# A change to a kernel

A Trainium2 kernel in Tile for eight cores. Each change is traced through the code before it is run; then its result is given, and at the end why.

## The inputs

From the reference program:

~~~python
D_MODEL = 1024
BATCH = 1
SEQ = 1024
DEPTH = 1
PLE_DIM = 256
D_MIX = D_MODEL
GDN_HEADS = 4
GDN_DK = 128
GDN_DV = 128
GDN_QK_W = GDN_HEADS * GDN_DK
GDN_V_W = GDN_HEADS * GDN_DV
GDN_CONV = 4
GDN_CHUNK = 64
CONF_CH = D_MIX - GDN_V_W
CONF_WIDTH = 31
N_GROUPS = 8
EXPERTS_PER_GROUP = 8
N_EXPERTS = N_GROUPS * EXPERTS_PER_GROUP
TOP_K = 2
D_EXPERT = 256
MOE_BLOCK = 128
EPS = 1e-6
IN_COLS = 2 * GDN_QK_W + 2 * GDN_V_W + 2 * GDN_HEADS + 2 * CONF_CH
kernel_name = 'hybrid_gdn_conformer_hmoe_block'
_drawn_inputs = setup_float32
def setup_float32(seed: int = 0) -> dict:
    key = jax.random.key(0)
    ks = jax.random.split(key, 24)
    f32 = jnp.float32
    def nrm(k, shape, scale):
        return jax.random.normal(k, shape, f32) * scale
    def gain(k, shape):
        return 1.0 + 0.05 * jax.random.normal(k, shape, f32)
    dt = jnp.exp(jax.random.uniform(ks[5], (DEPTH, GDN_HEADS), f32, np.log(1e-3), np.log(1e-1)))
    return {
        'x': nrm(ks[0], (BATCH, SEQ, D_MODEL), 1.0),
        'p': nrm(ks[1], (DEPTH, BATCH, SEQ, PLE_DIM), 1.0),
        'g_mix': gain(ks[2], (DEPTH, D_MODEL)),
        'w_in': nrm(ks[3], (DEPTH, D_MODEL, IN_COLS), D_MODEL ** -0.5),
        'w_conv_qkv': nrm(ks[4], (DEPTH, GDN_CONV, 2 * GDN_QK_W + GDN_V_W), GDN_CONV ** -0.5),
        'a_log': jnp.log(jax.random.uniform(ks[6], (DEPTH, GDN_HEADS), f32, 1.0, 16.0)),
        'dt_bias': dt + jnp.log(-jnp.expm1(-dt)),
        'g_gdn_out': gain(ks[7], (DEPTH, GDN_DV)),
        'b_glu': nrm(ks[8], (DEPTH, 2 * CONF_CH), 0.02),
        'w_conv_dw': nrm(ks[9], (DEPTH, CONF_WIDTH, CONF_CH), CONF_WIDTH ** -0.5),
        'b_conv_dw': nrm(ks[10], (DEPTH, CONF_CH), 0.02),
        'ln_conv_g': gain(ks[11], (DEPTH, CONF_CH)),
        'ln_conv_b': nrm(ks[12], (DEPTH, CONF_CH), 0.02),
        'w_out': nrm(ks[13], (DEPTH, D_MIX, D_MODEL), D_MIX ** -0.5),
        'g_moe': gain(ks[14], (DEPTH, D_MODEL)),
        'w_group_router': nrm(ks[15], (DEPTH, D_MODEL, N_GROUPS), D_MODEL ** -0.5),
        'w_expert_router': nrm(ks[16], (DEPTH, D_MODEL, N_EXPERTS), D_MODEL ** -0.5),
        'w_up': nrm(ks[17], (DEPTH, N_EXPERTS, D_MODEL, 2 * D_EXPERT), D_MODEL ** -0.5),
        'w_down': nrm(ks[18], (DEPTH, N_EXPERTS, D_EXPERT, D_MODEL), D_EXPERT ** -0.5),
        'g_ple': gain(ks[19], (DEPTH, D_MODEL)),
        'w_ple_gate': nrm(ks[20], (DEPTH, D_MODEL, D_MODEL), D_MODEL ** -0.5),
        'w_ple_proj': nrm(ks[21], (DEPTH, PLE_DIM, D_MODEL), PLE_DIM ** -0.5),
        'g_final': gain(ks[22], (D_MODEL,)),
    }
def setup_float32(seed=0):
    import zlib
    import numpy as np
    out = dict(_drawn_inputs(seed))
    spreads = {}
    factors = {'b_glu': 3.714, 'ln_conv_b': 4.496, 'g_ple': 6.908}
    for name, (base, spread) in spreads.items():
        noise = np.random.default_rng([zlib.crc32(name.encode()), seed]).standard_normal(out[name].shape)
        drawn = base * np.exp(spread * noise) if base else spread * noise
        out[name] = __import__('jax').numpy.asarray(drawn.astype(out[name].dtype))
    for name, factor in factors.items():
        out[name] = (out[name] * factor).astype(out[name].dtype)
    return out
def setup_inputs():
    return {k: jnp.asarray(v).astype(jnp.bfloat16) for k, v in setup_float32(0).items()}
~~~

## The kernel

This version passes the check below. Parts that the changes do not touch are left out, as marked.

~~~python
import math
import concourse.bass as bass
from concourse import mybir
from concourse.masks import make_identity
from concourse.libnrt import PhysicalAddress, get_dma_mask_from_physical, logical_to_physical_core_id
A = mybir.AluOpType
F = mybir.ActivationFunctionType
X = mybir.AxisListType
f32 = mybir.dt.float32
bf = mybir.dt.bfloat16
u32 = mybir.dt.uint32
ALL = [list(range(8))]
EPS = 1e-6
# ... lines 14 to 20 left out
def kernel(tc, ins, outs):
    nc = tc.nc
    out = outs[0]
    V, S, G, T = nc.vector, nc.scalar, nc.gpsimd, nc.tensor
# ... lines 25 to 30 left out
    vhd = V.snap(vpid // 2)
# ... lines 32 to 34 left out
    with P0c as P0, PSc as PS:
        def ps(tag="ps"):
            return PS.tile([128, 512], f32, name=tag, tag=tag, bufs=5 if tag == "ps" else 3)
        def psb(tag="ps"):
            return PS.tile([128, 1024], bf, name=tag + "b", tag=tag, bufs=5 if tag == "ps" else 3)
        def a2a(o, i, pat="R P S F -> S P R F", rep=False):
            with tc.collective(replica_groups=ALL, shared_outs=[o], sems=1) as cc:
                (recv,) = cc.sems
                if rep:
                    inc = cc.remote_dma_broadcast_einops(o, i, remote_sem=recv, repeat=pat)
                else:
                    inc = cc.remote_dma_broadcast_einops(o, i, remote_sem=recv, rearrange=pat)
                cc.wait_inc(recv, inc, acquire=[o])
# ... lines 48 to 52 left out
        xo = t("xo", [128, 1024])
        po = t("po", [128, 256])
        mixc = t("mixc", [128, 8, 64])
        mixg = t("mixg", [128, 8, 64])
        ident = t("ident", [128, 128])
        vT = t("vT", [128, 24], f32)
        gmoe, gple = vT[:, 0:8], vT[:, 8:16]
        epsc = t("epsc", [128, 1], f32)
# ... lines 61 to 65 left out
        mhalf = t("mhalf", [128, 8], f32)
# ... lines 67 to 72 left out
        q1 = lambda n, s, d=bf: P1.tile(s, d, name=n)
        f2 = lambda n: P1.tile([128, 512], f32, name=n, tag="f2", bufs=4)
        PEc = tc.sbuf_pool(name="pe", bufs=1, side="right")
        PE_ = PEc.__enter__()
        qe = lambda n, s, d=bf: PE_.tile(s, d, name=n)
        wo = q1("wo", [128, 8, 1024])
        xm = PE_.tile([128, 4, 1024], bf, name="xm", tag="xmdw")
        xh = qe("xh", [32, 1024])
        wi = qe("wi", [128, 6, 8, 128])
        wba = qe("wba", [128, 8, 8])
# ... lines 83 to 86 left out
        al4 = q1("al4", [128, 4])
# ... lines 88 to 95 left out
        S.dma_start(out=vA[0:8, :], in_=ins["g_mix"][0].rearrange("(k p) -> k p", p=128))
        for i in range(4):
            nc.sync.dma_start(out=xm[:, i, :], in_=x[bass.ds(j * 512 + 128 * i, 128), :])
        S.dma_start(out=wba[:], in_=wik[:, :, 2048:2056])
        S.dma_start(out=al4[:], in_=ins["a_log"][:, :].broadcast_to([128, 4]))
        S.dma_start(out=dt4[:], in_=ins["dt_bias"][:, :].broadcast_to([128, 4]))
        nc.sync.dma_start(out=xh[:], in_=x[bass.ds(j * 480, 32), :])
        ldw(0)
        nc.sync.dma_start(
# ... lines 105 to 111 stand in the diff
        for a in range(2):
            nc.sync.dma_start(out=vB[26 + a : 27 + a, :], in_=ins["b_glu"][:, bass.ds(hd * 128 + 512 * a, 128)])
# ... lines 114 to 135 left out
        sel4 = q1("sel4", [128, 64])
# ... lines 137 to 143 left out
        onef = q1("onef", [128, 128], f32)
# ... lines 145 to 148 left out
        jcol = q1("jcol", [128, 1], f32)
        V.tensor_copy(jcol[:], two[:, bass.ds(vj, 1)])
        ss = q1("ss", [128, 8], f32)
        V.memset(ss[:], 1024.0)
        gA = qe("gA", [128, 20], f32)
        pv = psb("pf")
        T.transpose(pv[:, 0:8], vA[0:8, :], ident[0:8, 0:8])
        V.tensor_copy(gA[:, 0:8], pv[:, 0:8])
        n1 = qe("n1", [128, 8, 544])
        jk_ = lambda: P1.tile([128, 1024], bf, name="junk", tag="f2", bufs=4)
        def tr_x(src, P, c0, w):
            pt = psb()
            for k in range(8):
                T.transpose(pt[:, k * 128 : k * 128 + w], src[:, k * 128 : k * 128 + 128], ident[0:P, 0:P])
            V.tensor_tensor(
                n1[:, :, c0 : c0 + w],
                pt[:].rearrange("p (k t) -> p k t", k=8)[:, :, 0:w],
                gA[:, 0:8].unsqueeze(2).broadcast_to([128, 8, w]),
# ... lines 167 to 198 stand in the diff
        sel(t3, [[64, 2], [1, 64]], A.is_ge, 0, -1)
        sel(t3, [[-64, 2], [0, 64]], A.is_ge, 0, 1)
# ... lines 201 to 219 left out
        for li in range(6):
# ... lines 221 to 226 left out
        oc = q1("oc", [128, 128])
# ... lines 228 to 236 left out
        kT, qT = kq[:, 0, :], kq[:, 1, :]
        vt = q1("vt", [128, 512])
        dq = qe("dq", [128, 12, 128])
        ba = q1("ba", [128, 4, 8], f32)
        sc = q1("sc", [128, 64], f32)
        bet, y, ay, g = sc[:, 0:4], sc[:, 4:8], sc[:, 8:12], sc[:, 12:16]
        eg = sc[:, 24:40]
        sk, br2, sq, ngc = sc[:, 40:44], sc[:, 44:48], sc[:, 48:52], sc[:, 52:56]
# ... lines 245 to 247 left out
        Dm = q1("Dm", [128, 512], f32)
        Dm3 = Dm[:].rearrange("p (i c) -> p i c", i=4)
        LT = q1("LT", [128, 4, 128])
        qkT = q1("qkT", [128, 4, 128])
        Tm = q1("Tm", [128, 4, 128])
        Um = q1("Um", [128, 4, 128])
        Mb = q1("Mb", [128, 6, 4, 128])
        nP = q1("nP", [128, 4, 128])
        vk = q1("vk", [128, 4, 256])
        kd = q1("kd", [128, 2, 4, 128])
        dg = q1("dg", [128, 8, 128])
        vB2 = qe("vB2", [128, 4], f32)
        vCT = qe("vCT", [128, 32], f32)
        bcv, ggo, bu, bgh = vB2[:, 0:1], vB2[:, 1:2], vB2[:, 2:3], vB2[:, 3:4]
# ... lines 262 to 264 left out
        fz = lambda n: P1.tile([128, 512], f32, name=n, tag="fz", bufs=3)
# ... lines 266 to 279 left out
        cT = q1("cT", [128, 8, 64])
        uw = q1("uw", [128, 4, 256])
# ... lines 282 to 285 left out
        Qd = q1("Qd", [128, 512])
        Qe = q1("Qe", [128, 512])
        Yt = q1("Yt", [128, 512])
        zs = q1("zs", [128, 512])
# ... lines 290 to 296 left out
        V.memset(e128[:], 16.0 * 128.0 * EPS)
        exc = tc.collective(replica_groups=ALL, shared_outs=[Sall[:], mixc[:], mixg[:]], sems=3)
# ... lines 299 to 314 stand in the diff
                    if k == 0:
                        tile[0] = ps("pf" if b else "ps")
                    T.matmul(tile[0][:, 0:272], lhsT=wi[:, b, k, :], rhs=n1[:, k, c], start=(k == 0), stop=(k == 7))
                return [(1, lambda k=k: one(k)) for k in range(8)]
            def rawev(b, hf, tile):
                c = slice(272 * hf, 272 * hf + 272)
                return lambda: V.tensor_tensor(raw[:, b, c], tile[0][:, 0:272], R[:, c], A.mult)
            pcs = {}
            def conv4m(b, i):
                if i == 0:
                    pcs[b] = ps("pf" if b else "ps")
                db = [1, 0, 2][b]
                T.matmul(pcs[b][:], lhsT=dq[:, 3 * i + db, :], rhs=raw[:, b, 29 + i : 29 + i + 512], start=(i == 0), stop=(i == 3))
            ths = {}
            def conv4t(b):
                ths[b] = f2("th")
                S.activation(ths[b][:], pcs[b][:], F.Tanh, scale=0.5)
# ... lines 332 to 417 stand in the diff
            conv4t(0)
            V.tensor_scalar(bet, bet, 0.5, 0.5, A.mult, A.add)
            pD = ps()
            for i in range(4):
# ... lines 422 to 436 stand in the diff
            for i in range(4):
                T.matmul(pG[:, 128 * i : 128 * i + 128], lhsT=kT[:, 128 * i : 128 * i + 128], rhs=kT[:, 128 * i : 128 * i + 128], start=True, stop=True)
            ptk = psb("pf")
            for i in range(4):
                T.transpose(ptk[:, 128 * i : 128 * i + 128], kT[:, 128 * i : 128 * i + 128], ident[:])
# ... lines 442 to 450 stand in the diff
            V.tensor_scalar(sk, pk[:, 0:4], 4 * EPS, None, A.add)
# ... lines 452 to 458 stand in the diff
                    V.scalar_tensor_tensor(LT[:, i, :], pG[:, 128 * i : 128 * i + 128], br2[:, i : i + 1], Dm3[:, i, :], A.mult, A.mult)
                lmb = lambda li: lm[:, li, :].unsqueeze(1).broadcast_to([128, 2, 128])
# ... lines 461 to 518 stand in the diff
                    V.tensor_copy(vT[:], pvb[:, 0:24])
                    V.tensor_copy(vB2[:], pvb[:, 24:28])
# ... lines 521 to 548 stand in the diff
                    T.matmul(pU[:, 0:256], lhsT=Um[:, i, :], rhs=vk[:, i, :], start=True, stop=True)
                    if i % 2:
                        S.activation(uw[:, i, :], pU[:, 0:256], F.Copy, scale=br2[:, i : i + 1])
# ... lines 552 to 558 stand in the diff
                        i = 2 * gp + m
                        T.matmul(pA[:, 128 * m : 128 * m + 128], lhsT=uw[:, i, 128:256], rhs=kd[:, h, i, :], start=False, stop=(m == 1), skip_group_check=True)
                    dst = AT[:, h, 2 * gp : 2 * gp + 2, :].rearrange("p i c -> p (i c)")
                    if h:
# ... lines 563 to 573 stand in the diff
                pks[n] = ps()
                T.matmul(pks[n][:, 0:128], lhsT=kd[:, h, i, :], rhs=uw[:, i, 0:128], start=True, stop=(n == 0))
            def xfm(n):
                i, h = n // 2, n % 2
                pX1 = ps()
# ... lines 579 to 596 stand in the diff
                T.matmul(pks[n][:, 0:128], lhsT=AT[:, h, i, :], rhs=Xp[:, n, :], start=False, stop=True)
                S.activation(Xp[:, n + 1, :], pks[n][:, 0:128], F.Copy)
# ... lines 599 to 695 stand in the diff
        PW = PWc.__enter__()
        wd[0] = PW.tile([128, 8, 2, 1024], bf, name="wd")
        G.tensor_copy(wd[0][0:1, 0:4, 0, 0:1], mixg[0:1, 0:4, 0:1])
# ... lines 699 to 713 stand in the diff
            st = q2_("st", [128, 24], f32)
# ... lines 715 to 741 left out
            def build_O(q):
                src = ps_[:].rearrange("p (c i) -> p c i", c=8)[:, :, 2 * q : 2 * q + 2]
# ... lines 744 to 762 left out
            ptp = psb("pf")
# ... lines 764 to 769 left out
            pz2 = [ps("pf"), ps("pf")]
# ... lines 771 to 797 left out
            with tc.collective(replica_groups=ALL, shared_outs=[r[:] for r in Xr], sems=4) as cc:
                incs = []
                for q in range(4):
# ... lines 801 to 814 left out
                    incs.append(cc.remote_dma_broadcast_einops(Xr[q][:].rearrange("p r k f -> p r (k f)"), Xs[:].rearrange("p r k f -> p r (k f)"), remote_sem=cc.sems[q], rearrange="R P S F -> S P R F"))
                for q in range(4):
                    cc.wait_inc(cc.sems[q], incs[q], acquire=[Xr[q][:]])
# ... lines 818 to 824 left out
            pc2 = [ps("pf"), ps("pf")]
# ... lines 826 to 922 left out
                pct = ps("pf")
# ... lines 924 to 953 left out
            pwm2 = ps("pf")
# ... lines 955 to 983 left out
            pwm3 = ps("pf")
# ... lines 985 to 1004 left out
            of = P2.tile([128, 1024], bf, name="of", tag="xrof")
            oa = [P2.tile([128, 8, 256], bf, name="oa%d" % n, tag="xs", bufs=4) for n in range(4)]
            with tc.collective(replica_groups=ALL, shared_outs=[o[:] for o in oa], sems=4) as cc:
# ... lines 1008 to 1010 left out
                for arm in tc.SwitchCoreId([mybir.EngineType.Pool]):
# ... lines 1012 to 1015 left out
                    for n in range(4):
                        cc.remote_dma(
                            oa[n][:, rank, :], of[:, 256 * n : 256 * n + 256],
                            remote_sem=cc.sems[n], pid=d0.pnc, routing_id=d0.rid, dma_engine_mask=masks[rank],
                        )
                    if rank == 0:
                        for n in range(4):
                            cc.wait_inc(cc.sems[n], sum(m.bit_count() for m in masks), acquire=[oa[n][:]])
# ... lines 1024 to 1030 left out
~~~

## The check

Each version is built for the chip and then run in the instruction-level simulator with its race detector on. The run must end, and the outputs must be finite and agree with the reference within bounds. A version can fail by a data race, a semaphore race, a deadlock, NaN or inf, wrong values, a read of memory that it has not written, or a refusal by the build. The simulator fills memory that was never written with NaN and refuses most reads of bytes that still belong to an earlier tile. Tile gives a tile its slot at its first write; tiles of one tag take their slots in the order in which the code first writes them, while other ready work may be reordered; a deadlock over slots is found when the kernel is built.

## Change 1, to the kernel above

~~~diff
--- before.py
+++ after.py
@@ -105,7 +105,7 @@
             out=vA[8:20, :],
             in_=ins["w_conv_qkv"][0].rearrange("i (b c) -> (i b) c", b=3)[:, bass.ds(hd * 128, 128)],
         )
-        for b in range(1, 6):
+        for b in (2, 4, 3, 1, 5):
             ldw(b)
         nc.sync.dma_start(out=vB[24:25, :], in_=ins["b_conv_dw"][:, :])
         nc.sync.dma_start(out=vB[25:26, :], in_=ins["g_gdn_out"][:, :])
@@ -167,32 +167,16 @@
                 A.mult,
             )
         for i in range(4):
+            if i == 3:
+                tr_x(xh[:], 32, 0, 32)
             tr_x(xm[:, i, :], 128, 32 + 128 * i, 128)
             S.activation(jk_()[:, :], xm[:, i, :], F.Square, accum_out=ss[:, i : i + 1])
-        tr_x(xh[:], 32, 0, 32)
         S.activation(jk_()[0:32, :], xh[:], F.Square, accum_out=ss[0:32, 4:5])
-        pba = ps("pf")
-        for i in range(4):
-            for k in range(8):
-                T.matmul(pba[:, 8 * i : 8 * i + 8], lhsT=n1[:, k, 32 + 128 * i : 160 + 128 * i], rhs=wba[:, k, :], start=(k == 0), stop=(k == 7))
         rs = q1("rs", [128, 8], f32)
-        S.activation(rs[:], ss[:], F.Ln, bias=epsc[:], scale=1.0 / 1024)
-        S.activation(rs[:], rs[:], F.Exp, scale=-0.5)
-        V.tensor_tensor(rs[:, 4:5], rs[:, 4:5], jcol[:], A.mult)
         dR_ = f2("dR")
         dR = dR_[:].rearrange("p (i c) -> p i c", i=4)
         dRh = qe("dRh", [32, 32], f32)
-        for i in range(4):
-            V.tensor_scalar(dR[:, i, :], ident[:], rs[:, i : i + 1], None, A.mult)
-        V.tensor_scalar(dRh[:], ident[0:32, 0:32], rs[0:32, 4:5], None, A.mult)
         R = qe("R", [128, 544], f32)
-        pR = ps("pf")
-        for i in range(4):
-            T.matmul(pR[:, 128 * i : 128 * i + 128], lhsT=onef[:], rhs=dR[:, i, :], start=True, stop=True)
-        pRh = ps("pf")
-        T.matmul(pRh[:, 0:32], lhsT=onef[0:32, :], rhs=dRh[:], start=True, stop=True)
-        S.activation(R[:, 32:544], pR[:], F.Copy)
-        S.activation(R[:, 0:32], pRh[:, 0:32], F.Copy)
         tri = q1("tri", [128, 128])
         G.memset(tri[:], 1.0)
         t3 = tri[:].rearrange("p (b c) -> p b c", b=2)
@@ -299,16 +283,35 @@
         cc = exc.__enter__()
         with tc.manual_schedule(engines={mybir.EngineType.PE, mybir.EngineType.DVE, mybir.EngineType.Activation}):
             class Fill:
-                def __init__(self, items):
-                    self.items, self.pos = items, 0
+                def __init__(self):
+                    self.items, self.pos, self.q, self.done = [], 0, [], set()
                 def take(self, n):
                     while self.pos < len(self.items):
-                        kind, fn = self.items[self.pos]
-                        if kind and n <= 0:
+                        w, fn = self.items[self.pos]
+                        if w and n <= 0:
                             return
-                        n -= kind
+                        n -= w
+                        self.pos += 1
                         fn()
-                        self.pos += 1
+                def slot(self, n=1):
+                    for _ in range(n):
+                        if self.q:
+                            name, fn = self.q.pop(0)
+                            fn()
+                            self.done.add(name)
+                def need(self, name):
+                    while name not in self.done:
+                        if self.q:
+                            self.slot()
+                        else:
+                            assert self.pos < len(self.items), name
+                            self.take(1)
+                def group(self, mms, parts, after=()):
+                    for x in after:
+                        self.items.append((0, lambda x=x: self.need(x)))
+                    self.items += mms
+                    self.items.append((0, lambda: self.q.extend(parts)))
+            FL = Fill()
             def mm8(b, hf, tile):
                 c = slice(272 * hf, 272 * hf + 272)
                 def one(k):
@@ -332,86 +335,130 @@
             def conv4v(b):
                 dst = vt[:] if b == 2 else kq[:, b, :]
                 V.scalar_tensor_tensor(dst, ths[b][:], 1.0, pcs[b][:], A.add, A.mult)
-            pvq = psb("pf")
+            pba = ps("pf")
+            pwx = ps()
+            def baproj(i):
+                for k in range(8):
+                    T.matmul(pba[:, 8 * i : 8 * i + 8], lhsT=n1[:, k, 32 + 128 * i : 160 + 128 * i], rhs=wba[:, k, :], start=(k == 0), stop=(k == 7))
+            def warm(n, w=512):
+                for _ in range(n):
+                    T.matmul(pwx[:, 0:w], lhsT=ident[:], rhs=xm[:, 0, 0:w], start=True, stop=True)
+            warm(2)
+            baproj(0)
+            warm(2)
+            baproj(1)
+            warm(3)
+            pvq = psb()
             T.transpose(pvq[:, 0:20], vA[0:20, :], ident[0:20, 0:20])
-            V.tensor_tensor(ba[:], pba[:, 0:32].rearrange("p (i c) -> p i c", c=8), rs[:, 0:4].unsqueeze(2).broadcast_to([128, 4, 8]), A.mult)
+            baproj(2)
+            warm(1)
             V.tensor_copy(gA[:, 8:20], pvq[:, 8:20])
-            for db in (1, 0, 2):
+            for db in (1, 2, 0):
                 G.tensor_tensor(
                     dq[:].rearrange("p (i b) c -> p b i c", b=3)[:, db],
                     ident[:].unsqueeze(1).broadcast_to([128, 4, 128]),
                     gA[:, 8:20].rearrange("p (i b) -> p b i", b=3)[:, db].unsqueeze(2).broadcast_to([128, 4, 128]),
                     A.mult,
                 )
+            tk = [[None], [None]]
+            for kind, fn in mm8(0, 0, tk[0]):
+                fn()
+            baproj(3)
             S.activation(al4[:], al4[:], F.Exp)
+            S.activation(rs[:], ss[:], F.Ln, bias=epsc[:], scale=1.0 / 1024)
+            S.activation(rs[:], rs[:], F.Exp, scale=-0.5)
+            for i in range(2):
+                S.activation(dR[:, i, :], ident[:], F.Copy, scale=rs[:, i : i + 1])
             V.tensor_copy(sc[:, 20:21], dt4[:, bass.ds(vhd, 1)])
+            V.tensor_copy(sc[:, 21:22], al4[:, bass.ds(vhd, 1)])
+            V.tensor_tensor(rs[:, 4:5], rs[:, 4:5], jcol[:], A.mult)
+            for i in (2, 3):
+                V.tensor_scalar(dR[:, i, :], ident[:], rs[:, i : i + 1], None, A.mult)
+            V.tensor_scalar(dRh[:], ident[0:32, 0:32], rs[0:32, 4:5], None, A.mult)
+            pR, pRh = ps("pf"), ps("pf")
+            for i in range(4):
+                T.matmul(pR[:, 128 * i : 128 * i + 128], lhsT=onef[:], rhs=dR[:, i, :], start=True, stop=True)
+            T.matmul(pRh[:, 0:32], lhsT=onef[0:32, :], rhs=dRh[:], start=True, stop=True)
+            V.tensor_tensor(ba[:], pba[:, 0:32].rearrange("p (i c) -> p i c", c=8), rs[:, 0:4].unsqueeze(2).broadcast_to([128, 4, 8]), A.mult)
             V.tensor_scalar(y.unsqueeze(2), ba[:, :, bass.ds(vhd + 4, 1)], sc[:, 20:21], None, A.add)
             V.scalar_tensor_tensor(ay, y, -1.0, y, A.mult, A.max)
             S.activation(ay, ay, F.Exp, scale=-1.0)
             S.activation(ay, ay, F.Ln, bias=1.0)
+            S.activation(R[:, 32:544], pR[:], F.Copy)
+            S.activation(R[:, 0:32], pRh[:, 0:32], F.Copy)
+            S.preload_act_table_set("exp_and_others")
             V.tensor_copy(bet.unsqueeze(2), ba[:, :, bass.ds(vhd, 1)])
-            V.tensor_copy(sc[:, 21:22], al4[:, bass.ds(vhd, 1)])
-            tk = [[None], [None]]
             for kind, fn in mm8(0, 1, tk[1]):
                 fn()
             V.scalar_tensor_tensor(g, y, 0.0, ay, A.max, A.add)
             V.tensor_scalar(g, g, sc[:, 21:22], -1.0, A.mult, A.mult)
-            rawev(0, 1, tk[1])()
-            for kind, fn in mm8(0, 0, tk[0]):
-                fn()
-            S.activation(bet, bet, F.Tanh, scale=0.5)
             V.tensor_copy(gb[:, 0], g)
             V.tensor_tensor(gl[:], g, gb[:, 0], A.subtract)
             V.tensor_copy(gb[:, 1], gl[:])
             rawev(0, 0, tk[0])()
+            rawev(0, 1, tk[1])()
+            S.activation(bet, bet, F.Tanh, scale=0.5)
             for i in range(4):
                 V.tensor_scalar(gt[:, 0, i, :], tri[:], g[:, i : i + 1], None, A.mult)
                 V.tensor_scalar(gt[:, 1, i, :], tri[:], gl[:, i : i + 1], None, A.mult)
-            tv, tq_, tz_ = [[None], [None]], [[None], [None]], [None]
-            tgt, tut = [[None], [None]], [[None], [None]]
             pg = ps()
             for a in range(2):
                 for x_, mk in enumerate((tri[:], sbd[:], hsel[:, 0, :], hsel[:, 1, :])):
                     T.matmul(pg[:, 4 * x_ : 4 * x_ + 4], lhsT=mk, rhs=gb[:, a], start=(a == 0 and x_ == 0), stop=(a == 1 and x_ == 3), skip_group_check=True)
             S.activation(eg, pg[:, 0:16], F.Exp)
+            tiles = {n: [None] for n in ("v1", "v0", "g1", "g0", "u1", "u0", "q1", "q0", "z")}
+            tg, tu, zt = {}, {}, {}
             def z_one(k):
                 if k == 0:
-                    tz_[0] = ps("pf")
-                T.matmul(tz_[0][:], lhsT=wi[:, 5, k, :], rhs=n1[:, k, 32:544], start=(k == 0), stop=(k == 7))
-            tg = {}
-            def zev():
-                zr = fz("zr")
-                V.tensor_tensor(zr[:], tz_[0][:], R[:, 32:544], A.mult)
-                tz = fz("tz")
-                S.activation(tz[:], zr[:], F.Tanh, scale=0.5)
-                V.scalar_tensor_tensor(zs[:], tz[:], 1.0, zr[:], A.add, A.mult)
-            def gev(hf):
+                    tiles["z"][0] = ps("pf")
+                T.matmul(tiles["z"][0][:], lhsT=wi[:, 5, k, :], rhs=n1[:, k, 32:544], start=(k == 0), stop=(k == 7))
+            def z_a():
+                zt["r"] = fz("zr")
+                V.tensor_tensor(zt["r"][:], tiles["z"][0][:], R[:, 32:544], A.mult)
+            def z_b():
+                zt["t"] = fz("tz")
+                S.activation(zt["t"][:], zt["r"][:], F.Tanh, scale=0.5)
+            def z_c():
+                V.scalar_tensor_tensor(zs[:], zt["t"][:], 1.0, zt["r"][:], A.add, A.mult)
+            def g_a(hf):
+                tg[hf] = fz("tg")
+                V.tensor_tensor(tg[hf][:, 0:272], tiles["g%d" % hf][0][:, 0:272], R[:, 272 * hf : 272 * hf + 272], A.mult)
+            def g_b(hf):
+                S.activation(tg[hf][:, 0:272], tg[hf][:, 0:272], F.Tanh, scale=0.5, bias=bgh)
+            def u_a(hf):
+                tu[hf] = fz("tu")
+                V.tensor_tensor(tu[hf][:, 0:272], tiles["u%d" % hf][0][:, 0:272], R[:, 272 * hf : 272 * hf + 272], A.mult)
+                G.tensor_scalar(tu[hf][:, 0:272], tu[hf][:, 0:272], bu, None, A.add)
+            def u_b(hf):
                 c = slice(272 * hf, 272 * hf + 272)
-                tg[hf] = fz("tg")
-                V.tensor_tensor(tg[hf][:, 0:272], tgt[hf][0][:, 0:272], R[:, c], A.mult)
-                S.activation(tg[hf][:, 0:272], tg[hf][:, 0:272], F.Tanh, scale=0.5, bias=bgh)
-            def uev(hf):
-                c = slice(272 * hf, 272 * hf + 272)
-                tu = fz("tu")
-                V.tensor_tensor(tu[:, 0:272], tut[hf][0][:, 0:272], R[:, c], A.mult)
-                S.activation(tu[:, 0:272], tu[:, 0:272], F.Identity, bias=bu)
-                V.scalar_tensor_tensor(u[:, c], tg[hf][:, 0:272], 1.0, tu[:, 0:272], A.add, A.mult)
-            grp = [
-                (mm8(2, 1, tv[1]), rawev(2, 1, tv[1])),
-                (mm8(2, 0, tv[0]), rawev(2, 0, tv[0])),
-                (mm8(1, 1, tq_[1]), rawev(1, 1, tq_[1])),
-                (mm8(1, 0, tq_[0]), rawev(1, 0, tq_[0])),
-                ([(1, lambda k=k: z_one(k)) for k in range(8)], zev),
-                (mm8(4, 1, tgt[1]), lambda: gev(1)),
-                (mm8(3, 1, tut[1]), lambda: uev(1)),
-                (mm8(4, 0, tgt[0]), lambda: gev(0)),
-                (mm8(3, 0, tut[0]), None),
-            ]
-            items, ev = [], None
-            for mms, fn in grp:
-                items += mms[:2] + ([(0, ev)] if ev else []) + mms[2:]
-                ev = fn
-            FL = Fill(items)
+                V.scalar_tensor_tensor(u[:, c], tg[hf][:, 0:272], 1.0, tu[hf][:, 0:272], A.add, A.mult)
+                if hf == 0:
+                    V.tensor_scalar(u[:, 0:32], u[:, 0:32], jcol[:], None, A.mult)
+            def u_c(b):
+                V.tensor_copy(u2[0:64, b, 2:544], u[64 * b : 64 * b + 64, 2:544])
+                V.tensor_copy(u2[64:128, b, 2:543], u[64 * b : 64 * b + 64, 3:544])
+            pcv = [None]
+            def tap(g_):
+                if g_ == 0:
+                    pcv[0] = ps("pf")
+                for b in range(2):
+                    T.matmul(pcv[0][64 * b : 64 * b + 64, :], lhsT=dw2[:, b, g_, :], rhs=u2[:, b, 2 + 2 * g_ : 514 + 2 * g_], start=(g_ == 0), stop=(g_ == 15), tile_position=(0, 64 * b))
+            FL.group(mm8(2, 1, tiles["v1"]), [("v1", rawev(2, 1, tiles["v1"]))])
+            FL.group(mm8(2, 0, tiles["v0"]), [("v0", rawev(2, 0, tiles["v0"]))])
+            FL.group(mm8(4, 1, tiles["g1"]), [("g1", lambda: g_a(1))], ["v1"])
+            FL.group([(2, lambda i=i: conv4m(2, i)) for i in range(4)], [("c2", lambda: conv4t(2)), ("vt", lambda: conv4v(2))], ["v0"])
+            FL.group(mm8(3, 1, tiles["u1"]), [("u1", lambda: u_a(1))], ["g1"])
+            FL.group(mm8(4, 0, tiles["g0"]), [("gb1", lambda: g_b(1)), ("g0", lambda: g_a(0)), ("ub1", lambda: u_b(1))], ["vt"])
+            FL.group(mm8(3, 0, tiles["u0"]), [("u0", lambda: u_a(0))], ["u1"])
+            FL.group(
+                mm8(1, 1, tiles["q1"]),
+                [("gb0", lambda: g_b(0)), ("q1", rawev(1, 1, tiles["q1"])), ("ub0", lambda: u_b(0))],
+                ["g0"],
+            )
+            FL.group(mm8(1, 0, tiles["q0"]), [("q0", rawev(1, 0, tiles["q0"])), ("uc0", lambda: u_c(0)), ("u2", lambda: u_c(1))], ["u0"])
+            FL.group([(2, lambda k=k: z_one(k)) for k in range(8)], [("z", z_a), ("zb", z_b), ("zs", z_c)], ["q1"])
+            FL.group([(2, lambda i=i: conv4m(1, i)) for i in range(4)], [("c1", lambda: conv4t(1)), ("qT", lambda: conv4v(1))], ["q0"])
+            FL.group([(2, lambda g_=g_: tap(g_)) for g_ in range(16)], [], ["z", "qT", "u2"])
             FL.take(2)
             for i in range(4):
                 conv4m(0, i)
@@ -422,15 +469,11 @@
                 T.matmul(pD[:, 128 * i : 128 * i + 128], lhsT=kst[:], rhs=gt[:, 0, i, :], start=True, stop=False)
                 T.matmul(pD[:, 128 * i : 128 * i + 128], lhsT=kst[:], rhs=gt[:, 1, i, :], start=False, stop=False)
                 T.matmul(pD[:, 128 * i : 128 * i + 128], lhsT=ident[:], rhs=neg[:], start=False, stop=True)
-            FL.take(3)
+            FL.take(4)
             conv4v(0)
             S.activation(Dm[:], pD[:], F.Exp)
-            def vkk(i):
-                S.activation(vk[:, i, 128:256], k4[:, i, :], F.Copy, scale=ngc[:, i : i + 1])
             def vkv(i):
                 S.activation(vk[:, i, 0:128], ptv[:, 128 * i : 128 * i + 128], F.Copy, scale=sq[:, i : i + 1])
-            def kd1(i):
-                S.activation(kd[64:128, 1, i, :], k4[64:128, i, :], F.Copy, scale=eg[64:128, 4 + i : 5 + i])
             k2 = P1.tile([128, 512], bf, name="k2", tag="kq2")
             V.tensor_tensor(k2[:], kT, kT, A.mult)
             pG = ps()
@@ -442,9 +485,9 @@
             k4 = ptk[:, 0:512].rearrange("p (i c) -> p i c", i=4)
             V.tensor_scalar(ngc, eg[:, 0:4], -1.0, None, A.mult)
             for i in range(4):
-                vkk(i)
-            kd1(0)
-            kd1(1)
+                S.activation(vk[:, i, 128:256], k4[:, i, :], F.Copy, scale=ngc[:, i : i + 1])
+            for i in range(4):
+                S.activation(kd[64:128, 1, i, :], k4[64:128, i, :], F.Copy, scale=eg[64:128, 4 + i : 5 + i])
             pk = ps()
             for i in range(4):
                 T.matmul(pk[:, i : i + 1], lhsT=k2[:, 128 * i : 128 * i + 128], rhs=ones[:, 0:1], start=True, stop=True)
@@ -452,7 +495,6 @@
             V.reciprocal(br2, sk)
             V.tensor_tensor(br2, br2, bet, A.mult)
             G.tensor_tensor(sq, sk, phalf[:, 0:4], A.pow)
-            pt0 = [None, None]
             for gp in range(2):
                 r = slice(2 * gp, 2 * gp + 2)
                 for i in (2 * gp, 2 * gp + 1):
@@ -461,58 +503,65 @@
                 V.tensor_tensor(Mb[:, 0, r], LT[:, r], lmb(0), A.mult)
                 V.tensor_tensor(Um[:, r], ident[:].unsqueeze(1).broadcast_to([128, 2, 128]), Mb[:, 0, r], A.subtract)
                 V.tensor_tensor(Mb[:, 1, r], LT[:, r], lmb(1), A.mult)
-                FL.take(5 if gp else 9)
-                pt0[gp] = psb()
-                for i in (2 * gp, 2 * gp + 1):
-                    T.transpose(pt0[gp][:, 128 * (i % 2) : 128 * (i % 2) + 128], Um[:, i, :], ident[:])
-                S.activation(Tm[:, r].rearrange("p i c -> p (i c)"), pt0[gp][:, 0:256], F.Copy)
-                kd1(2 + gp)
+            V.tensor_tensor(kd[0:64, 0], k4[0:64], eg[0:64, 4:8].unsqueeze(2).broadcast_to([64, 4, 128]), A.mult)
             for li in range(2, 6):
                 G.tensor_tensor(Mb[:, li], LT[:], lm[:, li, :].unsqueeze(1).broadcast_to([128, 4, 128]), A.mult)
             G.tensor_tensor(dg[:], ident[:].unsqueeze(1).broadcast_to([128, 8, 128]), eg[:, 8:16].unsqueeze(2).broadcast_to([128, 8, 128]), A.mult)
             dE = P1.tile([128, 4, 128], bf, name="dE", tag="kq2")
             G.tensor_tensor(dE[:], ident[:].unsqueeze(1).broadcast_to([128, 4, 128]), eg[:, 0:4].unsqueeze(2).broadcast_to([128, 4, 128]), A.mult)
-            V.tensor_tensor(kd[0:64, 0], k4[0:64], eg[0:64, 4:8].unsqueeze(2).broadcast_to([64, 4, 128]), A.mult)
-            FA = [0, 0, 1, 1, 1, 2]
-            FB = [0, 0, 1, 3, 3, 4]
-            for li in range(1, 6):
-                pPs, pTs, pXs = {}, {}, {}
-                for gp in range(2):
-                    r = slice(2 * gp, 2 * gp + 2)
-                    pPs[gp] = ps()
+            dwu = PE_.tile([128, 4096], bf, name="dwu", tag="xmdw")
+            dw2 = dwu[:, 0:2048].rearrange("p (b g c) -> p b g c", b=2, g=16)
+            u2 = dwu[:, 2048:3136].rearrange("p (b t) -> p b t", b=2)
+            def Um0T(gp):
+                r = slice(2 * gp, 2 * gp + 2)
+                pt0 = psb()
+                for i in (2 * gp, 2 * gp + 1):
+                    T.transpose(pt0[:, 128 * (i % 2) : 128 * (i % 2) + 128], Um[:, i, :], ident[:])
+                S.activation(Tm[:, r].rearrange("p i c -> p (i c)"), pt0[:, 0:256], F.Copy)
+            pTs = {}
+            def lvP(li, gp):
+                r = slice(2 * gp, 2 * gp + 2)
+                pP = ps()
+                for ii in range(2):
+                    i = 2 * gp + ii
+                    T.matmul(pP[:, 128 * ii : 128 * ii + 128], lhsT=Mb[:, li, i, :], rhs=Tm[:, i, :], start=True, stop=True)
+                S.activation(nP[:, r, :].rearrange("p i c -> p (i c)"), pP[:, 0:256], F.Copy, scale=-1.0)
+                if li < 5:
+                    pTs[gp] = ps()
+                    for ii in range(2):
+                        T.matmul(pTs[gp][:, 128 * ii : 128 * ii + 128], lhsT=ident[:], rhs=Tm[:, 2 * gp + ii, :], start=(ii == 0), stop=False, skip_group_check=True)
+            def lvT(li, gp):
+                r = slice(2 * gp, 2 * gp + 2)
+                if li < 5:
                     for ii in range(2):
                         i = 2 * gp + ii
-                        T.matmul(pPs[gp][:, 128 * ii : 128 * ii + 128], lhsT=Mb[:, li, i, :], rhs=Tm[:, i, :], start=True, stop=True)
-                    S.activation(nP[:, r, :].rearrange("p i c -> p (i c)"), pPs[gp][:, 0:256], F.Copy, scale=-1.0)
-                FL.take(FA[li])
+                        T.matmul(pTs[gp][:, 128 * ii : 128 * ii + 128], lhsT=Um[:, i, :], rhs=nP[:, i, :], start=False, stop=(ii == 1), skip_group_check=True)
+                pX = ps()
+                for ii in range(2):
+                    i = 2 * gp + ii
+                    T.matmul(pX[:, 128 * ii : 128 * ii + 128], lhsT=nP[:, i, :], rhs=Um[:, i, :], start=True, stop=True)
                 if li < 5:
-                    for gp in range(2):
-                        pTs[gp] = ps()
-                        for ii in range(2):
-                            T.matmul(pTs[gp][:, 128 * ii : 128 * ii + 128], lhsT=ident[:], rhs=Tm[:, 2 * gp + ii, :], start=(ii == 0), stop=False, skip_group_check=True)
-                for gp in range(2):
-                    r = slice(2 * gp, 2 * gp + 2)
-                    if li < 5:
-                        for ii in range(2):
-                            i = 2 * gp + ii
-                            T.matmul(pTs[gp][:, 128 * ii : 128 * ii + 128], lhsT=Um[:, i, :], rhs=nP[:, i, :], start=False, stop=(ii == 1), skip_group_check=True)
-                    pXs[gp] = ps()
-                    for ii in range(2):
-                        i = 2 * gp + ii
-                        T.matmul(pXs[gp][:, 128 * ii : 128 * ii + 128], lhsT=nP[:, i, :], rhs=Um[:, i, :], start=True, stop=True)
-                    if li < 5:
-                        S.activation(Tm[:, r, :].rearrange("p i c -> p (i c)"), pTs[gp][:, 0:256], F.Copy)
-                    V.tensor_tensor(Um[:, r, :], pXs[gp][:, 0:256].rearrange("p (i c) -> p i c", i=2), Um[:, r, :], A.add)
+                    S.activation(Tm[:, r, :].rearrange("p i c -> p (i c)"), pTs[gp][:, 0:256], F.Copy)
+                V.tensor_tensor(Um[:, r, :], pX[:, 0:256].rearrange("p (i c) -> p i c", i=2), Um[:, r, :], A.add)
+            FL.take(11)
+            Um0T(0)
+            FL.take(4)
+            lvP(1, 0)
+            FL.take(1)
+            Um0T(1)
+            FL.take(2)
+            for li in range(1, 6):
+                if li > 1:
+                    lvP(li, 0)
+                    FL.take(3)
+                lvT(li, 0)
+                FL.slot()
+                lvP(li, 1)
+                FL.take(3)
+                lvT(li, 1)
+                FL.slot()
                 if li == 1:
-                    conv4m(2, 0)
-                    conv4m(2, 1)
-                if li == 2:
-                    conv4m(2, 2)
-                    conv4m(2, 3)
-                    conv4t(2)
-                    conv4v(2)
-                if li == 3:
-                    FL.take(FB[li])
+                    FL.need("v0")
                     pvb = psb("pf")
                     T.transpose(pvb[:, 0:28], vB[0:28, :], ident[0:28, 0:28])
                     T.transpose(pvb[:, 64:96], vC[:], ident[0:32, 0:32])
@@ -521,28 +570,23 @@
                     V.tensor_copy(vCT[:], pvb[:, 64:96])
                     V.tensor_scalar(vT[:, 16:24], vT[:, 16:24], 0.5, None, A.mult)
                     V.tensor_scalar(vB2[:, 3:4], vB2[:, 3:4], 0.5, None, A.mult)
-                if li == 4:
+                    for hf in range(2):
+                        G.tensor_tensor(
+                            dwu[:, 1024 * hf : 1024 * hf + 1024].rearrange("p (a c) -> p a c", a=16),
+                            sel4[:].unsqueeze(1).broadcast_to([128, 16, 64]),
+                            vCT[:, 16 * hf : 16 * hf + 16].unsqueeze(2).broadcast_to([128, 16, 64]),
+                            A.mult,
+                        )
+                    G.memset(u2[64:128, :, 543:544], 0.0)
+                if li == 3:
                     ptv = psb("pf")
                     for i in range(4):
                         T.transpose(ptv[:, 128 * i : 128 * i + 128], vt[:, 128 * i : 128 * i + 128], ident[:])
-                    FL.take(FB[li])
                     vkv(0)
-                if li == 5:
-                    FL.take(FB[li])
                     vkv(1)
+                if li == 4:
                     vkv(2)
                     vkv(3)
-            dwu = PE_.tile([128, 4096], bf, name="dwu", tag="xmdw")
-            dw2 = dwu[:, 0:2048].rearrange("p (b g c) -> p b g c", b=2, g=16)
-            u2 = dwu[:, 2048:3136].rearrange("p (b t) -> p b t", b=2)
-            for hf in range(2):
-                G.tensor_tensor(
-                    dwu[:, 1024 * hf : 1024 * hf + 1024].rearrange("p (a c) -> p a c", a=16),
-                    sel4[:].unsqueeze(1).broadcast_to([128, 16, 64]),
-                    vCT[:, 16 * hf : 16 * hf + 16].unsqueeze(2).broadcast_to([128, 16, 64]),
-                    A.mult,
-                )
-            G.memset(u2[64:128, :, 543:544], 0.0)
             def mk_uw(gp):
                 for i in (2 * gp, 2 * gp + 1):
                     pU = ps()
@@ -552,7 +596,7 @@
                     else:
                         V.tensor_scalar(uw[:, i, :], pU[:, 0:256], br2[:, i : i + 1], None, A.mult)
             def mk_AT(gp):
-                for h in range(2):
+                for h in (1, 0):
                     pA = ps()
                     T.matmul(pA[:, 0:256], lhsT=ident[:], rhs=dg[:, 4 * h + 2 * gp : 4 * h + 2 * gp + 2, :], start=True, stop=False, skip_group_check=True)
                     for m in range(2):
@@ -563,11 +607,6 @@
                         V.tensor_copy(dst, pA[:, 0:256])
                     else:
                         S.activation(dst, pA[:, 0:256], F.Copy)
-            pcv = ps("pf")
-            def taps(lo, hi):
-                for g_ in range(lo, hi):
-                    for b in range(2):
-                        T.matmul(pcv[64 * b : 64 * b + 64, :], lhsT=dw2[:, b, g_, :], rhs=u2[:, b, 2 + 2 * g_ : 514 + 2 * g_], start=(g_ == 0), stop=(g_ == 15), tile_position=(0, 64 * b))
             pks = {}
             def kdm(n):
                 i, h = n // 2, n % 2
@@ -579,18 +618,15 @@
                 T.matmul(pX1[:, 0:128], lhsT=AT[:, h, i, :], rhs=Xf[:, n, :], start=True, stop=True)
                 S.activation(Xf[:, n + 1, :], pX1[:, 0:128], F.Copy)
             mk_uw(0)
+            FL.take(1)
             mk_uw(1)
-            for i in range(4):
-                conv4m(1, i)
+            FL.take(3)
             kdm(0)
             S.activation(Xp[:, 1, :], pks[0][:, 0:128], F.Copy)
             mk_AT(0)
-            FL.take(3)
+            kdm(1)
             mk_AT(1)
-            kdm(1)
             FL.take(2)
-            conv4t(1)
-            conv4v(1)
             q2 = P1.tile([128, 512], bf, name="q2", tag="kq2")
             for n in range(1, 8):
                 i, h = n // 2, n % 2
@@ -599,97 +635,104 @@
                 if n < 7:
                     kdm(n + 1)
                 xfm(n - 1)
-                if n == 3:
+                FL.slot(2)
+                if n == 4:
                     pE = ps("pf")
                     T.matmul(pE[:], lhsT=ones[:], rhs=dE[:].rearrange("p i c -> p (i c)"), start=True, stop=True)
-                    G.tensor_tensor(q2[:], qT, qT, A.mult)
-                    pGq = ps("pf")
-                    for i in range(4):
-                        T.matmul(pGq[:, 128 * i : 128 * i + 128], lhsT=kT[:, 128 * i : 128 * i + 128], rhs=qT[:, 128 * i : 128 * i + 128], start=True, stop=True)
-                    V.tensor_tensor(qkT[:].rearrange("p i c -> p (i c)"), pGq[:], Dm[:], A.mult)
-                    V.tensor_tensor(Qd[:], qT, pE[:], A.mult)
-                elif n == 6:
-                    pQ = ps("pf")
-                    for i in range(4):
-                        T.matmul(pQ[:, 128 * i : 128 * i + 128], lhsT=uw[:, i, 128:256], rhs=qkT[:, i, :], start=True, stop=True)
-                    V.tensor_tensor(Qe[:], Qd[:], pQ[:], A.add)
+                    egb = f2("egb")
+                    V.tensor_copy(egb[:], pE[:])
                 else:
                     FL.take(3)
             inc0 = cc.remote_dma_broadcast_einops(Sall[:], Xp[:, 8, :], remote_sem=cc.sems[0], repeat="R P F -> S P R F")
             cc.wait_inc(cc.sems[0], inc0, acquire=[Sall[:]])
             ldue([2], Sall[0:1, 0, 0:1])
+            FL.need("zs")
+            FL.need("qT")
+            G.tensor_tensor(q2[:], qT, qT, A.mult)
+            S.preload_act_table_set("natural_log_exp_and_others")
+            pGq = ps()
+            for i in range(4):
+                T.matmul(pGq[:, 128 * i : 128 * i + 128], lhsT=kT[:, 128 * i : 128 * i + 128], rhs=qT[:, 128 * i : 128 * i + 128], start=True, stop=True)
+            V.tensor_tensor(qkT[:].rearrange("p i c -> p (i c)"), pGq[:], Dm[:], A.mult)
+            V.tensor_tensor(Qd[:], qT, egb[:], A.mult)
+            FL.need("u2")
+            FL.take(4)
+            pQ = ps()
+            for i in range(4):
+                T.matmul(pQ[:, 128 * i : 128 * i + 128], lhsT=uw[:, i, 128:256], rhs=qkT[:, i, :], start=True, stop=True)
+            V.tensor_tensor(Qe[:], Qd[:], pQ[:], A.add)
+            po_ = ps()
+            for i in range(4):
+                T.matmul(po_[:, 128 * i : 128 * i + 128], lhsT=uw[:, i, 0:128], rhs=qkT[:, i, :], start=(i == 0), stop=False, skip_group_check=True)
+            FL.take(4)
             pY = ps()
             for n in range(8):
                 T.matmul(pY[:, 64 * n : 64 * n + 64], lhsT=Xf[:, n, :], rhs=Qe[:, 64 * n : 64 * n + 64], start=True, stop=True)
             S.activation(Yt[:], pY[:], F.Copy)
-            po_ = ps()
-            for i in range(4):
-                T.matmul(po_[:, 128 * i : 128 * i + 128], lhsT=uw[:, i, 0:128], rhs=qkT[:, i, :], start=(i == 0), stop=False, skip_group_check=True)
             for n in range(8):
                 T.matmul(po_[:, 64 * n : 64 * n + 64], lhsT=Xp[:, n, :], rhs=Qe[:, 64 * n : 64 * n + 64], start=False, stop=False, skip_group_check=True)
+            FL.take(8)
             pM = ps()
             T.matmul(pM[:], lhsT=e128[:], rhs=q2[:], start=True, stop=False)
-            pl_ = S.preload_act_table_set("natural_log_exp_and_others")
-            FL.take(12)
             V.tensor_scalar(Sin[:], Sall[:, bass.ds(vsl, 1), :].rearrange("p a b -> p (a b)"), jcol[:], None, A.mult)
             T.matmul(po_[:], lhsT=Sin[:], rhs=Yt[:], start=False, stop=True, skip_group_check=True)
             S.activation(o2[:], po_[:], F.Square)
             V.scalar_tensor_tensor(oz[:], po_[:], ggo, zs[:], A.mult, A.mult)
-            FL.take(5)
+            FL.take(99)
+            V.tensor_scalar(cT[:].rearrange("p a b -> p (a b)"), pcv[0][:], 0.5, bcv, A.mult, A.add)
+            inc2 = cc.remote_dma_broadcast_einops(mixc[:], cT[:], remote_sem=cc.sems[1], rearrange="R P S F -> S P R F")
             T.matmul(pM[:], lhsT=o128[:], rhs=o2[:], start=False, stop=True)
-            FL.take(99)
             fr = f2("fr")
             S.activation(fr[:], pM[:], F.Ln, bias=eps2c[:])
             S.activation(frb[:], fr[:], F.Exp, scale=-0.5)
             yg = q1("yg", [128, 8, 64])
             V.tensor_tensor(yg[:].rearrange("p a b -> p (a b)"), oz[:], frb[:], A.mult)
-            uev(0)
-            V.tensor_scalar(u[:, 0:32], u[:, 0:32], jcol[:], None, A.mult)
-            for b in range(2):
-                V.tensor_copy(u2[0:64, b, 2:544], u[64 * b : 64 * b + 64, 2:544])
-                V.tensor_copy(u2[64:128, b, 2:543], u[64 * b : 64 * b + 64, 3:544])
-            taps(0, 16)
             inc1 = cc.remote_dma_broadcast_einops(mixg[:], yg[:], remote_sem=cc.sems[2], rearrange="R P S F -> S P R F")
-            S.activation(cT[:].rearrange("p a b -> p (a b)"), pcv[:], F.Identity, bias=bcv, scale=0.5)
-            inc2 = cc.remote_dma_broadcast_einops(mixc[:], cT[:], remote_sem=cc.sems[1], rearrange="R P S F -> S P R F")
-            cc.wait_inc(cc.sems[2], inc1, acquire=[mixg[:]])
             cc.wait_inc(cc.sems[1], inc2, acquire=[mixc[:]])
+            phs = [ps("pf"), ps("pf")]
+            for n in range(2):
+                T.matmul(phs[n][:], lhsT=ident[:], rhs=xo[:, 512 * n : 512 * n + 512], start=True, stop=False)
+            pww = ps()
+            for _ in range(6):
+                T.matmul(pww[:], lhsT=ident[:], rhs=wo[:, 0, 0:512], start=True, stop=True)
             c2 = q1("c2", [128, 512])
             mc = mixc[:].rearrange("p a b -> p (a b)")
             V.tensor_tensor(c2[:], mc, mc, A.mult)
             pS = ps("pf")
-            for h in range(4):
-                T.matmul(pS[:, 0:128], lhsT=oc[:], rhs=mc[:, 128 * h : 128 * h + 128], start=(h == 0), stop=(h == 3))
             for a, src in ((0, mc), (1, c2[:])):
                 for h in range(4):
-                    T.matmul(pS[:, 128 + a : 129 + a], lhsT=src[:, 128 * h : 128 * h + 128], rhs=oc[:, 0:1], start=(h == 0), stop=(h == 3))
+                    T.matmul(pS[:, 128 * a : 128 * a + 128], lhsT=oc[:], rhs=src[:, 128 * h : 128 * h + 128], start=(h == 0), stop=(h == 3))
             lt_ = P1.tile([128, 512], f32, name="lt", tag="fz", bufs=3)
-            mu = lt_[:, 0:128]
-            V.tensor_copy(lt_[:, 0:130], pS[:, 0:130])
-            v1, v2 = lt_[:, 130:131], lt_[:, 131:132]
-            V.tensor_tensor(v1, lt_[:, 128:129], lt_[:, 128:129], A.mult)
-            V.tensor_tensor(v1, lt_[:, 129:130], v1, A.subtract)
-            V.tensor_scalar(v1, v1, 0.0, EPS, A.max, A.add)
-            G.tensor_tensor(v1, v1, mhalf[:, 0:1], A.pow)
-            dl = lt_[:, 256:384]
+            mu, v1 = lt_[:, 0:128], lt_[:, 128:256]
+            V.tensor_copy(mu, pS[:, 0:128])
+            V.tensor_tensor(v1, mu, mu, A.mult)
+            V.tensor_tensor(v1, pS[:, 128:256], v1, A.subtract)
+            V.tensor_scalar(v1, v1, 0.0, None, A.max)
+            S.activation(v1, v1, F.Ln, bias=epsc[:])
+            S.activation(v1, v1, F.Exp, scale=-0.5)
+            S.preload_act_table_set("exp_and_others")
             cnb_ = P1.tile([128, 512], f32, name="cnb", tag="fz", bufs=3)
             cnb = cnb_[:].rearrange("p (i c) -> p i c", i=4)
             cn_ = P1.tile([128, 512], f32, name="cn", tag="fz", bufs=3)
             cn = cn_[:].rearrange("p (i c) -> p i c", i=4)
             V.tensor_tensor(cn, mc.rearrange("p (h c) -> p h c", h=4), mu.unsqueeze(1).broadcast_to([128, 4, 128]), A.subtract)
-            V.tensor_scalar(dl, ident[:], v1, None, A.mult)
-            pS2 = ps("pf")
-            T.matmul(pS2[:, 0:128], lhsT=onef[:], rhs=dl, start=True, stop=True)
-            for h in range(4):
-                V.scalar_tensor_tensor(cn[:, h, :], cn[:, h, :], vT[:, 16 + h : 17 + h], pS2[:, 0:128], A.mult, A.mult)
+            cc.wait_inc(cc.sems[2], inc1, acquire=[mixg[:]])
+            for n in range(2):
+                for h in range(4):
+                    T.matmul(phs[n][:], lhsT=mixg[:, 2 * h : 2 * h + 2, :], rhs=wo[:, h, 512 * n : 512 * n + 512], start=False, stop=False)
             tl_ = P1.tile([128, 512], f32, name="tl", tag="f2", bufs=4)
             tl = tl_[:].rearrange("p (i c) -> p i c", i=4)
             yc = q1("yc", [128, 4, 128])
             for h in range(4):
+                V.scalar_tensor_tensor(cn[:, h, :], cn[:, h, :], vT[:, 16 + h : 17 + h], v1, A.mult, A.mult)
+                G.tensor_scalar(cnb[:, h, :], cn[:, h, :], vT[:, 20 + h : 21 + h], None, A.add)
                 S.activation(tl[:, h, :], cn[:, h, :], F.Tanh, bias=vT[:, 20 + h : 21 + h])
-                V.tensor_scalar(cnb[:, h, :], cn[:, h, :], vT[:, 20 + h : 21 + h], None, A.add)
+            for _ in range(4):
+                T.matmul(pww[:], lhsT=ident[:], rhs=wo[:, 0, 0:512], start=True, stop=True)
             for h in range(4):
                 V.scalar_tensor_tensor(yc[:, h, :], tl[:, h, :], 1.0, cnb[:, h, :], A.add, A.mult)
+                for n in range(2):
+                    T.matmul(phs[n][:], lhsT=yc[:, h, :], rhs=wo[:, 4 + h, 512 * n : 512 * n + 512], start=False, stop=(h == 3))
         exc.__exit__(None, None, None)
         PEc.__exit__(None, None, None)
         PWc = tc.sbuf_pool(name="pw", bufs=1, side="right", reuse_waits="tile")
@@ -699,15 +742,6 @@
         G.tensor_copy(wu[0:1, 3:5, 0, 0:1], mixg[0:1, 0:2, 0:1])
         for l, e in ((ldd, 0), (ldd, 1), (ldd, 2), (ldu, 3), (ldd, 3), (ldu, 4)):
             l(e)
-        phs = [ps("pf"), ps("pf")]
-        for n in range(2):
-            T.matmul(phs[n][:], lhsT=ident[:], rhs=xo[:, 512 * n : 512 * n + 512], start=True, stop=False)
-        for n in range(2):
-            for h in range(4):
-                T.matmul(phs[n][:], lhsT=mixg[:, 2 * h : 2 * h + 2, :], rhs=wo[:, h, 512 * n : 512 * n + 512], start=False, stop=False)
-        for n in range(2):
-            for h in range(4):
-                T.matmul(phs[n][:], lhsT=yc[:, h, :], rhs=wo[:, 4 + h, 512 * n : 512 * n + 512], start=False, stop=(h == 3))
         P1c.__exit__(None, None, None)
         with tc.sbuf_pool(name="p2", bufs=1, reuse_waits="tile") as P2:
             q2_ = lambda n, s, d=bf: P2.tile(s, d, name=n)
~~~

### Trace

1. The hunks, in diff order.
 - Weight blocks `ldw(b)` load in the order 2, 4, 3, 1, 5.
 - `tr_x(xh…)` moves before `i == 3`. The `pba`, `rs`, `dR`, `pR` and `R` work moves below.
 - `Fill` gains a part queue with `slot`, `need` and `group`.
 - Warm matmuls write `pwx` (tag ps). `pvq` moves from tag pf to ps. Tags f2, fz, ps and pf get new orders.
 - Gate, z and conv work become queue parts, and the taps become a group with no parts. `u_a` adds its bias on Pool.
 - The level loop becomes `Um0T`, `lvP`, `lvT`. `dwu` (tag xmdw) is written at `li == 1`.
 - `egb` (tag f2) copies `pE`. `pGq` and `pQ` move to ps.
 - `cT` goes out before `yg`, and the waits swap. LayerNorm variance becomes 128 columns of `pS`. `phs` and `pww` enter the manual block.

2. Early reads. `baproj(0)` reads `n1` columns 32:160 and `mm8(0, 0)` reads 0:272. All `tr_x` calls precede both, with the halo columns 0:32 written at i = 3. `ss[:, 4:5]` has its memset and its Square before Ln. `dR` is filled by ACT for i = 0, 1 and by DVE for 2, 3 before the `pR` matmuls. Both `R` copies precede the first `rawev` in the code, so Tile records the dependence. `ba` reads `pba` after `baproj(3)`. Every reader has its writer ahead.

3. `pba` keeps one bank while its four groups run one after another. Each `start=(k == 0)` clears written-bits over the bank. Does that lose an earlier group? The Trainium skill's PSUM page says only the bits are cleared and not the data, and the earlier group has already stopped. The values stand. `pS` with two 128-column groups closes the same way.

4. Tag pf, three slots: `pba`, `pR`, `pRh` fill it, and all are read before v1's first matmul. Running `take` by hand:
 - `take(2)` and `take(4)` do v1 k 0..5. `ptk` joins and its last reader is the `kd[0:64, 0]` line.
 - `take(11)`: v1 k 6, 7 and v0 k 0..7 use ten. The zero-weight items queue v0 and run `need("v1")`, then g1 k 0 is written. v1 and `ptk` are already read.
 - `take(4)`, `take(1)`, `take(2)` finish g1; `need("v0")` runs.
 - li = 1: `slot` runs g1; `take(3)` runs two c2 matmuls; `pvb` is written with `pcs[2]` live. Two of three.
 - li = 2: the other two c2 matmuls, slot c2, u1 k 0..2, slot vt.
 - li = 3: u1 finishes, g0 k 0, slot u1, then `ptv`. g0 and `ptv` are live.
 - li = 4 reads `ptv` out. li = 5: g0 finishes, u0 k 0..4, slots gb1 and g0.
No allocation here needs a release that is written later.

5. The recurrence, same tag. After `mk_uw(1)`, u0 finishes and q1 k 0 is written; g0 has been read. n = 1: ub1 and u0 run. n = 2: q1 finishes, q0 k 0. n = 3: gb0, q1. n = 4: ub0, then `pE` beside q0. n = 6: q0 finishes, z k 0 beside q0. n = 7: q0 and uc0 run. `need("zs")` pops u2, finishes z and runs z, zb, zs. `need("qT")` runs the four c1 matmuls; the inner `need("qT")` runs c1 and qT. Could the nested call repeat an item? `self.pos += 1` stands before `fn()`, so it does not.

6. Does `need` ever meet an exhausted list? The group order is v1, v0, g1, c2, u1, g0, u0, q1, q0, z, c1, taps. Each `after` name belongs to an earlier group, whose parts are queued by then. The assertion cannot fire.

7. Tag fz, three slots: `tg[1]`, `tu[1]`, `tg[0]` are all live at n = 1. The queue runs ub1 before u0, so `u_b(1)` frees two before `tu[0]` is written. ub0 runs before `zr` and `tz`. Then `lt`, `cnb`, `cn` follow zs. In tag f2 the `th` tiles, `egb` and `fr` are brief: `egb` lives to `Qd`, with `th[1]` and no more than four live.

8. Tag ps, five slots. A level holds `pP`, `pTs` and `pX` of one half, and at most a neighbour's tile. In the recurrence there are two `pks` and one `pX1`. The tail holds `po_`, `pY`, `pM`. `pwx` and `pww` have no reader; their last matmul ends them. All fit.

9. `dwu` shares the one slot of `xm`. Does a warm matmul read `xm` later? The last `warm(1)` is before the `dq` work, well ahead of the Pool write at `li == 1`. `vCT` is copied just before that write. Slot column 543 of the upper half of `u2` is memset, and `u_c` writes 2:544 and 2:543. The last tap reads 32:544. All bytes are written.

10. Bias pointers. `bu`, `bgh` and `bcv` come from `vB2`, written at li = 1. `u_a(1)` first uses `bu` at li = 3 and `g_b(1)` uses `bgh` at li = 5. Pool's add touches only SBUF; the PSUM product is by DVE. The skill's ban on Pool reaching PSUM is respected.

11. The conv parts: `conv4m(2)` needs both raw halves, given by `need("v0")` behind v1. `vt` is ready at li = 2, before `ptv`. `conv4m(1)` follows q1 and q0. `u_b(0)` also masks `u[:, 0:32]` before uc0. Taps come 2, 2, 4, then 8 pairs under `take(99)`; `cT` reads `pcv` afterwards.

12. Levels. `lvP(1, 0)` needs `Tm` of half 0 from `Um0T(0)`. `lvP(1, 1)` needs half 1 from `Um0T(1)`, and later `lvP(li, 1)` need it from the previous `lvT(·, 1)`. `nP` halves are disjoint, and `Mb` 2..5 come from Pool. The arithmetic per half is unchanged.

13. `po_` opens with the clear at i = 0 only; later groups find clear bits and overwrite, then the n loop and the `Sin` product add. Order with `pY` does not matter to the value.

14. Exchange. Both sends precede both waits, on `sems[1]` and `sems[2]` separately. A core cannot withhold `yg` while waiting for `mixc`, as the code has it. Each consumer of `mixg` follows its wait.

15. LayerNorm: `oc` as `lhsT` broadcasts the mean of `c2` as it did for `mc`, so `v1` matches `mu` per token. Ln with `epsc` then Exp at -0.5 gives the inverse root. No DVE line takes two PSUM inputs. `phs` pair plus `pS` fill pf exactly, with `pcv` already read by `cT`.

16. Nothing found fails. The riskiest new access is `pS` in pf beside two open `phs` banks; the `cT` line reading `pcv` first closes it. Unprinted lines leave a remainder of doubt. The forecast is a pass.

Verdict before the run: it passes the check (chance of passing: 86 in 100).

### Result

The version passed the check.

## Why change 1 passed

A near version deadlocked:

~~~text
concourse.bass_interp.DeadlockException: Deadlock detected!
Tile tu_838 (needed by I-839, InstTensorTensor from kernel.py::430) is waiting for a slot of tag 'fz' of pool 'p1' (bufs=3); all of that tag's slots are held by tg_613, tg_773, tu_715.
Tile pf_876 (needed by I-877, InstMatmult from kernel.py::641) is waiting for a slot of tag 'pf' (without tag= or offset=, a tile's tag is its name) of pool 'ps' (bufs=3); all of that tag's slots are held by pf_766, pf_801, pf_853.
If the tiles on a line above must be live at the same time, raise bufs= for their tag or give some of them another tag.
[cut]
~~~

From that version to this one:

~~~diff
--- before.py
+++ after.py
@@ -449,9 +449,9 @@
             FL.group([(2, lambda i=i: conv4m(2, i)) for i in range(4)], [("c2", lambda: conv4t(2)), ("vt", lambda: conv4v(2))], ["v0"])
             FL.group(mm8(3, 1, tiles["u1"]), [("u1", lambda: u_a(1))], ["g1"])
-            FL.group(mm8(4, 0, tiles["g0"]), [("g0", lambda: g_a(0))], ["vt"])
+            FL.group(mm8(4, 0, tiles["g0"]), [("gb1", lambda: g_b(1)), ("g0", lambda: g_a(0)), ("ub1", lambda: u_b(1))], ["vt"])
             FL.group(mm8(3, 0, tiles["u0"]), [("u0", lambda: u_a(0))], ["u1"])
             FL.group(
                 mm8(1, 1, tiles["q1"]),
-                [("q1", rawev(1, 1, tiles["q1"])), ("gb1", lambda: g_b(1)), ("ub1", lambda: u_b(1)), ("gb0", lambda: g_b(0)), ("ub0", lambda: u_b(0))],
+                [("gb0", lambda: g_b(0)), ("q1", rawev(1, 1, tiles["q1"])), ("ub0", lambda: u_b(0))],
                 ["g0"],
             )
@@ -561,6 +561,6 @@
                 lvT(li, 1)
                 FL.slot()
-                if li == 2:
-                    FL.need("vt")
+                if li == 1:
+                    FL.need("v0")
                     pvb = psb("pf")
                     T.transpose(pvb[:, 0:28], vB[0:28, :], ident[0:28, 0:28])
~~~

The place most likely to break is tag `fz`, with `bufs=3`. `g_a(1)`, `u_a(1)` and `g_a(0)` fill its three slots, and `u_a(0)` writes a fourth tile, `tu[0]`. That write needs an earlier tile to have had its last read first. The last reader of `tg[1]` and `tu[1]` is `u_b(1)`.

Here the part list of the g0 group, `("gb1", …), ("g0", …), ("ub1", …)`, is queued before `("u0", …)`. In the `n == 1` trip `FL.slot(2)` therefore pops ub1 and then u0, so two slots are free when `tu[0]` is written.

In the near version gb1 and ub1 stood in the q1 group's list, behind u0 in the queue. `u_a(0)` and `u_b(1)` both run on Vector, which `tc.manual_schedule` names among its engines, so `u_a(0)` waited for slots whose releasing instruction came after it. The message shows this: `tu_838` waits while `tg_613`, `tg_773` and `tu_715` hold the slots.

The `pf_876` line is likely a consequence. `pE` needs a bank, and u0's unread tile is likely one of the three holders. The rule comes from the code's order, `bufs=3` and the message. The moved `pvb` need not be involved.

On a chip. No chip run of this version is shown, and a pass in the simulator leaves that open.

The trace in hindsight. Step 7 decided it: it set `tg[1]`, `tu[1]` and `tg[0]` against three slots and saw that "The queue runs ub1 before u0". The queue trips of steps 4 and 5 fix that moment, and recounted they hold: u0's last matmuls come in the `take(3)` after `mk_uw(1)`, ub1 and u0 pop at n = 1, and ub0 at n = 4. The pass settles the slot counts of fz, pf, ps and f2, which the build checks, and the left-out lines mentioned in step 16, as far as the check covers them.

To carry over. When parts are queued on engines with a manual schedule, check for each tile beyond a tag's `bufs` that the last reader of an earlier tile is queued ahead of the new tile's first write.
